# Last fox pair and early memory-head chunks: input load order, carry buffers, step placement and on-chip layout

A Trainium2 kernel in raw Bass, reviewed for correctness before it was run.

## The reference

~~~python
import jax, jax.numpy as jnp
from jax import lax
import numpy as np
D_MODEL = 1024
BATCH = 1
SEQ = 2048
DEPTH = 1
M_HEADS = 4
M_DH = D_MODEL // 8
M_W = M_HEADS * M_DH
M_CHUNK = 64
CONV_K = 4
F_HEADS = 8
F_DH = D_MODEL // 16
F_W = F_HEADS * F_DH
Q_BLOCK = 128
D_MIX = M_W + F_W
EPS = 1e-6
SPLITS = (M_W, M_W, M_W, M_W, M_W, M_HEADS, M_HEADS,
          F_W, F_W, F_W, F_W, F_HEADS)
SPLIT_IDX = [int(s) for s in np.cumsum(SPLITS)[:-1]]
D_IN = int(sum(SPLITS))
kernel_name = "hymba_mlstm_fox_adaln_layer"
def rms_norm(x, g):
    xf = x.astype(jnp.float32)
    y = xf * lax.rsqrt(jnp.mean(xf * xf, axis=-1, keepdims=True) + EPS)
    return (y * g.astype(jnp.float32)).astype(x.dtype)
def head_layer_norm(x, g):
    xf = x.astype(jnp.float32)
    mu = jnp.mean(xf, axis=-1, keepdims=True)
    var = jnp.mean((xf - mu) ** 2, axis=-1, keepdims=True)
    y = (xf - mu) * lax.rsqrt(var + EPS)
    y = y.reshape(x.shape[:-2] + (x.shape[-2] * x.shape[-1],))
    return (y * g.astype(jnp.float32)).astype(x.dtype)
def causal_depthwise_conv(x, w, b):
    rhs = w.reshape(CONV_K, 1, x.shape[-1])
    y = lax.conv_general_dilated(x, rhs.astype(x.dtype), window_strides=(1,),
                                 padding=[(CONV_K - 1, 0)],
                                 dimension_numbers=('NWC', 'WIO', 'NWC'),
                                 feature_group_count=x.shape[-1])
    return y + b
def mlstm_chunkwise(q, k, v, ig, lf):
    B, H, S, d = q.shape
    L = M_CHUNK
    NC = S // L
    def to_chunks(a):
        return jnp.moveaxis(a.reshape(a.shape[:2] + (NC, L) + a.shape[3:]), 2, 0)
    qc, kc, vc = to_chunks(q), to_chunks(k), to_chunks(v)
    ic = to_chunks(ig)
    bc = jnp.cumsum(to_chunks(lf), axis=-1)
    causal = jnp.tril(jnp.ones((L, L), dtype=bool))
    def step(carry, inp):
        C, n, m = carry
        qj, kj, vj, ij, bj = inp
        D = bj[..., :, None] - bj[..., None, :] + ij[..., None, :]
        D = jnp.where(causal, D, -jnp.inf)
        inter = bj + m[..., None]
        m_t = jnp.maximum(inter, jnp.max(D, axis=-1))
        w_inter = jnp.exp(inter - m_t)
        s = jnp.einsum('bhtd,bhsd->bhts', qj, kj) * jnp.exp(D - m_t[..., None])
        num = (w_inter[..., None] * jnp.einsum('bhtd,bhde->bhte', qj, C)
               + jnp.einsum('bhts,bhse->bhte', s, vj))
        den = w_inter * jnp.einsum('bhtd,bhd->bht', qj, n) + jnp.sum(s, axis=-1)
        h = num / jnp.maximum(jnp.abs(den), jnp.exp(-m_t))[..., None]
        bL = bj[..., -1]
        a = bL[..., None] - bj + ij
        m_new = jnp.maximum(bL + m, jnp.max(a, axis=-1))
        decay = jnp.exp(bL + m - m_new)
        ws = jnp.exp(a - m_new[..., None])
        C_new = decay[..., None, None] * C + jnp.einsum('bhs,bhsd,bhse->bhde', ws, kj, vj)
        n_new = decay[..., None] * n + jnp.einsum('bhs,bhsd->bhd', ws, kj)
        return (C_new, n_new, m_new), h
    init = (jnp.zeros((B, H, d, d), jnp.float32), jnp.zeros((B, H, d), jnp.float32),
            jnp.zeros((B, H), jnp.float32))
    _, hs = lax.scan(step, init, (qc, kc, vc, ic, bc))
    return hs.transpose(1, 0, 3, 2, 4).reshape(B, S, H, d)
def forgetting_attention(q, k, v, logf):
    B, H, S, d = q.shape
    NB = S // Q_BLOCK
    F = jnp.cumsum(logf, axis=-1)
    qb = q.reshape(B, H, NB, Q_BLOCK, d).transpose(2, 0, 1, 3, 4)
    Fb = F.reshape(B, H, NB, Q_BLOCK).transpose(2, 0, 1, 3)
    kpos = jnp.arange(S)
    scale = 1.0 / np.sqrt(d)
    def block(args):
        qi, Fi, i = args
        qpos = i * Q_BLOCK + jnp.arange(Q_BLOCK)
        logits = (jnp.einsum('bhqd,bhkd->bhqk', qi, k).astype(jnp.float32) * scale
                  + Fi[..., :, None] - F[..., None, :])
        logits = jnp.where(kpos[None, :] <= qpos[:, None], logits, -jnp.inf)
        p = jax.nn.softmax(logits, axis=-1)
        return jnp.einsum('bhqk,bhkd->bhqd', p.astype(v.dtype), v)
    out = lax.map(block, (qb, Fb, jnp.arange(NB)))
    return out.transpose(1, 0, 3, 2, 4).reshape(B, S, H, d)
def setup_inputs(seed: int = 0) -> dict:
    key = jax.random.key(seed)
    ks = jax.random.split(key, 16)
    f32 = jnp.float32
    x = jax.random.normal(ks[0], (BATCH, SEQ, D_MODEL), f32)
    c = jax.random.normal(ks[1], (BATCH, D_MODEL), f32)
    norm_g = 1.0 + 0.02 * jax.random.normal(ks[2], (DEPTH, D_MODEL), f32)
    w_ada = 0.5 * D_MODEL ** -0.5 * jax.random.normal(ks[3], (DEPTH, D_MODEL, 3 * D_MODEL), f32)
    b_ada = 0.02 * jax.random.normal(ks[4], (DEPTH, 3 * D_MODEL), f32)
    w_in = D_MODEL ** -0.5 * jax.random.normal(ks[5], (DEPTH, D_MODEL, D_IN), f32)
    conv_w = CONV_K ** -0.5 * jax.random.normal(ks[6], (DEPTH, CONV_K, 2 * M_W), f32)
    conv_b = 0.01 * jax.random.normal(ks[7], (DEPTH, 2 * M_W), f32)
    b_igate = 0.1 * jax.random.normal(ks[8], (DEPTH, M_HEADS), f32)
    b_fgate_m = (jnp.linspace(3.0, 6.0, M_HEADS, dtype=f32)[None, :]
                 + 0.1 * jax.random.normal(ks[9], (DEPTH, M_HEADS), f32))
    mlstm_norm_g = 1.0 + 0.02 * jax.random.normal(ks[10], (DEPTH, M_W), f32)
    b_fgate_f = (jnp.linspace(1.0, 5.0, F_HEADS, dtype=f32)[None, :]
                 + 0.1 * jax.random.normal(ks[11], (DEPTH, F_HEADS), f32))
    fox_qnorm_g = 1.0 + 0.02 * jax.random.normal(ks[12], (DEPTH, F_DH), f32)
    fox_knorm_g = 1.0 + 0.02 * jax.random.normal(ks[13], (DEPTH, F_DH), f32)
    w_out = D_MIX ** -0.5 * jax.random.normal(ks[14], (DEPTH, D_MIX, D_MODEL), f32)
    return {"x": x, "c": c, "norm_g": norm_g, "w_ada": w_ada, "b_ada": b_ada,
            "w_in": w_in, "conv_w": conv_w, "conv_b": conv_b, "b_igate": b_igate,
            "b_fgate_m": b_fgate_m, "mlstm_norm_g": mlstm_norm_g, "b_fgate_f": b_fgate_f,
            "fox_qnorm_g": fox_qnorm_g, "fox_knorm_g": fox_knorm_g, "w_out": w_out}
def reference(x, c, norm_g, w_ada, b_ada, w_in, conv_w, conv_b, b_igate, b_fgate_m,
              mlstm_norm_g, b_fgate_f, fox_qnorm_g, fox_knorm_g, w_out):
    B, S, _ = x.shape
    f32 = jnp.float32
    for l in range(DEPTH):
        mod = c @ w_ada[l] + b_ada[l]
        shift, scale, gate = jnp.split(mod, 3, axis=-1)
        h = rms_norm(x, norm_g[l]) * (1.0 + scale[:, None, :]) + shift[:, None, :]
        u = h @ w_in[l]
        (m_q, m_k, m_v, m_o, m_z, m_i, m_f,
         f_q, f_k, f_v, f_z, f_f) = jnp.split(u, SPLIT_IDX, axis=-1)
        qk = jax.nn.silu(causal_depthwise_conv(jnp.concatenate([m_q, m_k], axis=-1),
                                               conv_w[l], conv_b[l]))
        mq, mk = jnp.split(qk, 2, axis=-1)
        to_bhsd = lambda a, H, d: a.reshape(B, S, H, d).transpose(0, 2, 1, 3).astype(f32)
        mq = to_bhsd(mq, M_HEADS, M_DH)
        mk = to_bhsd(mk, M_HEADS, M_DH) * (1.0 / np.sqrt(M_DH))
        mv = to_bhsd(m_v, M_HEADS, M_DH)
        ig = (m_i.astype(f32) + b_igate[l].astype(f32)).transpose(0, 2, 1)
        lf = jax.nn.log_sigmoid(m_f.astype(f32) + b_fgate_m[l].astype(f32)).transpose(0, 2, 1)
        h_m = mlstm_chunkwise(mq, mk, mv, ig, lf)
        h_m = jax.nn.sigmoid(m_o.astype(f32)).reshape(B, S, M_HEADS, M_DH) * h_m
        y_m = head_layer_norm(h_m, mlstm_norm_g[l]).astype(x.dtype) * jax.nn.silu(m_z)
        fq = rms_norm(f_q.reshape(B, S, F_HEADS, F_DH), fox_qnorm_g[l]).transpose(0, 2, 1, 3)
        fk = rms_norm(f_k.reshape(B, S, F_HEADS, F_DH), fox_knorm_g[l]).transpose(0, 2, 1, 3)
        fv = f_v.reshape(B, S, F_HEADS, F_DH).transpose(0, 2, 1, 3)
        logf = jax.nn.log_sigmoid(f_f.astype(f32) + b_fgate_f[l].astype(f32)).transpose(0, 2, 1)
        h_f = forgetting_attention(fq, fk, fv, logf)
        y_f = h_f.reshape(B, S, F_W).astype(x.dtype) * jax.nn.silu(f_z)
        y = jnp.concatenate([y_m, y_f], axis=-1) @ w_out[l]
        x = x + gate[:, None, :] * y
    return x
_drawn_inputs = setup_inputs
def setup_inputs(seed=0):
    import zlib
    import numpy as np
    out = dict(_drawn_inputs(seed))
    spreads = {}
    factors = {'norm_g': 6.396,
     'b_ada': 2.937,
     'conv_b': 64.0,
     'b_igate': 64.0,
     'mlstm_norm_g': 29.023,
     'fox_qnorm_g': 8.0,
     'fox_knorm_g': 8.0}
    for name, (base, spread) in spreads.items():
        noise = np.random.default_rng([zlib.crc32(name.encode()), seed]).standard_normal(out[name].shape)
        drawn = base * np.exp(spread * noise) if base else spread * noise
        out[name] = __import__('jax').numpy.asarray(drawn.astype(out[name].dtype))
    for name, factor in factors.items():
        out[name] = (out[name] * factor).astype(out[name].dtype)
    return out
~~~

## The kernel before

This version passed the check below.

Parts that the change does not touch are left out, as marked.

~~~python
import math
from contextlib import ExitStack
import concourse.bass as bass
from concourse import mybir
F32 = mybir.dt.float32
F32R = mybir.dt.float32r
ALU = mybir.AluOpType
ACT = mybir.ActivationFunctionType
AX_X = mybir.AxisListType.X
P = 128
D_MODEL = 1024
SEQ = 2048
EPS = 1e-6
KT = D_MODEL // P
TT = SEQ // P
NB = 512
TB = SEQ // NB
M_HEADS, M_DH = 4, 128
F_HEADS, F_DH = 8, 64
M_W, F_W = M_HEADS * M_DH, F_HEADS * F_DH
CONV_K = 4
M_GATES = 5 * M_W
F_Q = M_GATES + 2 * M_HEADS
F_GATES = F_Q + 4 * F_W
D_IN = F_GATES + F_HEADS
M_TILES = 5 * M_W // P
F_TILES = 4 * F_W // P
U_TILES = M_TILES + F_TILES
HEADS_IN_TILE = P // F_DH
ADA_ROWS = (CONV_K + 1) * 2 * M_HEADS + 2 + M_HEADS
PARAM_ROWS = ADA_ROWS + 3 * KT
CHUNK = 128
CHUNKS = SEQ // CHUNK
A_FV, A_MV, A_MO, A_MQ, A_MK, A_MZ, A_FZ = (i * M_HEADS for i in range(7))
COL_G, COL_WS, COL_EM = range(3)
NORM_GAIN = (CONV_K + 1) * 2 * M_HEADS + 2
EXP_MAX = 88.0
MASKED = -1e30
EARLY_FROM = 147
ROW_I, ROW_F, ROW_FF = 0, 32, 64
ROW_LOW = 16
GATE_ROWS = ROW_FF + ROW_LOW + F_HEADS
def modulate_and_project(nc, block, a, scratch, keep, fox):
    with ExitStack() as ctx:
        def sb(name, shape, dt=F32):
            return ctx.enter_context(nc.sbuf_tensor("a_" + name, shape, dt))
        def sem(name):
            return ctx.enter_context(nc.semaphore("a_" + name))
        params, qk_gain = keep["params"], keep["qk_gain"]
        w_land, w_hi, w_lo = keep["w_in_land"], keep["w_in_hi"], keep["w_in_lo"]
        h_hi = sb("h_hi", [P, KT, SEQ], F32R)
        with nc.sbuf_tensor("a_ada_rows", [P, KT, SEQ], F32) as ada_land:
# ... lines 53 to 61 left out
        with ExitStack() as late:
            def lsb(name, shape, dt=F32):
                return late.enter_context(nc.sbuf_tensor("a1_" + name, shape, dt))
            w_gates = lsb("w_gates", [P, KT, GATE_ROWS], F32R)
            u_copy, work, stage = keep["u_copy"], keep["work"], keep["stage"]
            ps_u = late.enter_context(nc.psum_tensor("a1_ps_u", [P, 2, TB, NB], F32))
            RING = 4
            PIECES = ((0, 2), (2, 4), (4, 6), (6, 7), (7, 8))
            PAIRS_OF_TILES = TT // 2
            ring = [u_copy[:, 0], u_copy[:, 1], work[:, :], stage[:, 1]]
            ON_ACT = 2
# ... lines 73 to 75 left out
            G_PAIRS = NB // P // 2
# ... lines 77 to 125 left out
            FF, F, I = range(3)
            HC = M_HEADS * CHUNKS
# ... lines 128 to 170 left out
            G = M_HEADS
            LOADS = ((2, 3 * G - 2, F_Q + 2 * P), (3 * G, 2 * G, 2 * M_W), (5 * G, 2 * G, 0), (7 * G, G, 4 * M_W),
                     (8 * G, G, F_Q + 3 * F_W))
            NORM, TURN, CONV, SILU = 0, 2 * G, 5 * G, 7 * G
            END = 9 * G
            assert END == U_TILES and G % 2 == 0
            PARTS = [slice(0, (TB - 1) * NB), slice((TB - 1) * NB, SEQ)]
# ... lines 178 to 243 left out
            def _(pool):
# ... lines 245 to 273 left out
                pool.wait_ge(finished, 1 + 2)
                pool.dma_start(scratch["gate_rows"], stage[0:GATE_ROWS, 0, :]).then_inc(stored, 16)
                def store(out, j, sb_view):
                    pool.wait_ge(finished, j + 4)
# ... lines 278 to 293 left out
                for kind, row, heads in ((FF, ROW_FF, F_HEADS), (F, ROW_F, M_HEADS), (I, ROW_I, M_HEADS)):
                    for buf, first in ((pre, row), (pre_low, row + ROW_LOW)):
                        pool.dma_start(buf[0:heads * CHUNKS, kind, :], scratch["gate_rows"][first:first + heads, :].rearrange(
                            "h (c t) -> (h c) t", t=CHUNK)).then_inc(rows_loaded, 16)
                store_array(TURN + 1)
                store_array(TURN + 2)
                store_array(TURN + 3)
                pool.wait_ge(step["neg_sum_ready"], 1)
                pool.dma_start(as_rows("f_end"), neg_sum[:, CHUNK - 1:]).then_inc(ends_stored, 16)
                pool.wait_ge(step["b_ready"], 1)
                pool.dma_start(as_rows("b_end"), b_sum[:, CHUNK - 1:]).then_inc(ends_stored, 16)
                pool.wait_ge(step["local_ready"], 1)
                pool.dma_start(as_rows("g_end"), g_local[:, CHUNK - 1:]).then_inc(ends_stored, 16)
                pool.wait_ge(ends_stored, 3 * 16)
                pool.dma_start(m_ends[:, 0, :], scratch["b_end"]).then_inc(ends_loaded, 16)
# ... lines 309 to 312 left out
                pool.wait_ge(step["m_next_ready"], 1)
                pool.dma_start(scratch["m_prev"], m_next[:, 0:CHUNKS]).then_inc(carries_stored, 16)
                pool.wait_ge(step["f_next_ready"], 1)
                pool.dma_start(scratch["f_before"], f_next[:, 0:CHUNKS]).then_inc(carries_stored, 16)
                pool.wait_ge(carries_stored, 2 * 16)
                pool.dma_start(m_col[:, :], as_rows("m_prev")).then_inc(carries_loaded, 16)
                pool.dma_start(neg_before[:, :], as_rows("f_before")).then_inc(carries_loaded, 16)
                store_array(TURN + 6)
                pool.wait_ge(step["decay_ready"], 1)
                pool.dma_start(scratch["m_decay"], decay[:, :]).then_inc(gates_stored, 16)
                store_array(TURN + 7)
                pool.wait_ge(step["neg_all_ready"], 1)
                pool.dma_start(scratch["f_negF"].rearrange("h (c t) -> (h c) t", t=CHUNK), neg_all[:, :]
                               ).then_inc(gates_stored, 16)
                pool.wait_ge(step["g_max_ready"], 1)
                pool.dma_start(scratch["m_G"].rearrange("h (c t) -> (h c) t", t=CHUNK), g_max[:, :]).then_inc(gates_stored, 16)
                pool.wait_ge(step["exponentials"], 1)
                pool.dma_start(scratch["to_turn"], to_turn[:, :, :]).then_inc(gates_stored, 16)
                with pool.Fori(2 * G, END - TURN - 1) as n:
                    store(scratch["arrays"][bass.ds(n * P, P), :], n + TURN, stage[:, 0, :])
# ... lines 333 to 337 left out
            def _(dve):
# ... lines 339 to 348 left out
                dve.tensor_copy(c_cols[:, :], ps_h[0][:, 0:KT]).then_inc(c_ready, 1)
                def inverse(i):
                    dve.wait_ge(rms_ready, i + 1)
                    dve.reciprocal(rstd[:, 2 * i:2 * i + 2], rms[:, 2 * i:2 * i + 2]).then_inc(rstd_ready, 1)
# ... lines 353 to 549 left out
            def _(pe):
# ... lines 551 to 635 left out
                PER_TURN = 5 * KT // KT
# ... lines 637 to 670 left out
            def _(act):
# ... lines 672 to 734 left out
                for j in range(TURN, TURN + 2 * G):
# ... lines 736 to 743 left out
                    if j == TURN + 5:
                        act.wait_ge(step["decay_log"], 1)
                        act.activation(decay[:, :], decay[:, :], ACT.Exp).then_inc(step["decay_ready"], 1)
                    if j == TURN + 7:
                        act.wait_ge(step["exponents"], 2)
                        act.activation(to_turn[:, 1:3, :], to_turn[:, 1:3, :], ACT.Exp).then_inc(step["exponentials"], 1)
                act.preload_act_table(ACT.Sigmoid)
                with act.Fori(0, G // 2) as n:
# ... lines 752 to 776 left out
def load_fox_q(sp, scratch, fox, pair, J):
    sp.dma_start(fox["q"][J].bitcast(F32), scratch["qkT"][:, pair * P:(pair + 1) * P, J * NB:(J + 1) * NB].rearrange(
        "s p c -> p s c")).then_inc(fox["landed"][J], 16)
def load_fox_k(sp, scratch, fox, pair, c):
    rows = slice(F_W + pair * P, F_W + (pair + 1) * P)
    sp.dma_start(fox["k"][c].bitcast(F32), scratch["qkT"][:, rows, c * NB:(c + 1) * NB].rearrange(
        "s p c -> p s c")).then_inc(fox["landed"][c], 16)
def load_fox_neg_f(sp, scratch, fox, pair, c):
    sp.dma_start(fox["neg_f"][c], scratch["f_negF"][pair * HEADS_IN_TILE:(pair + 1) * HEADS_IN_TILE, c * NB:(c + 1) * NB]
                 .unsqueeze(0).broadcast_to([P, HEADS_IN_TILE, NB])).then_inc(fox["landed"][c], 16)
FOX_LANDED = 3 * 16
def load_fox_v(sp, scratch, fox, half, pair):
    cols = slice(half * SEQ // 2, (half + 1) * SEQ // 2)
    sp.dma_start(fox["v_tok"][:, :, :, :].rearrange("p t h d -> p (t h d)")[:, cols],
                 scratch["arrays"][(A_FV + pair) * P:(A_FV + pair + 1) * P, cols]).then_inc(fox["v_landed"][half], 16)
def fox_z(fox, pair, J):
    return fox["first_z"] if (pair, J) == (0, 0) else fox["gate_z"][:, J * NB:(J + 1) * NB]
def load_fox_z(sp, scratch, fox, pair, J):
    cols = slice(J * NB, (J + 1) * NB)
    sp.dma_start(fox_z(fox, pair, J), scratch["arrays"][(A_FZ + pair) * P:(A_FZ + pair + 1) * P, cols]
                 ).then_inc(fox["z_landed"][J == TB - 1], 16)
def forgetting_heads(nc, block, a, scratch, keep, fox, w_land):
    with ExitStack() as ctx:
        def sb(name, shape, dt=F32):
            return ctx.enter_context(nc.sbuf_tensor("f_" + name, shape, dt))
        def psum(name, shape):
            return ctx.enter_context(nc.psum_tensor("f_" + name, shape, F32))
        def sem(name):
            return ctx.enter_context(nc.semaphore("f_" + name))
        QT = NB // P
        GROUPS = TT // QT
        HP = HEADS_IN_TILE
        PAIRS = F_HEADS // HP
        SLOTS = 2
        T_BANKS = 3
        HI, LO = range(2)
        q_in, k_in, neg_f, v_tok, gate_z = (fox[name] for name in ("q", "k", "neg_f", "v_tok", "gate_z"))
        landed, v_landed, z_landed = fox["landed"], fox["v_landed"], fox["z_landed"]
        W_LAND = KT * D_MODEL
        BLOCK2 = (GROUPS - 1) * NB
        IN_W = W_LAND // BLOCK2
        REST = (HP * QT - IN_W) * BLOCK2
# ... lines 819 to 821 left out
        FIRST_HEAD = P * QT * (QT + 1) // 2
# ... lines 823 to 872 left out
        def columns_of(J, kt):
            return max(0, kt - QT * J) * P
        STEPS = [(n, J, kt) for n in range(PAIRS) for J in range(GROUPS) for kt in range(key_tiles(J))]
        CHUNKS_OF = [(n, J, r, c, NB if c < J else (r + 1) * P, c == J)
                     for n in range(PAIRS) for J in range(GROUPS) for r in range(QT) for c in range(J + 1)]
        PER_PAIR = len(STEPS) // PAIRS
        LAST_CHUNK = [m for m, chunk in enumerate(CHUNKS_OF) if chunk[-1]]
        assert len(CHUNKS_OF) == len(STEPS)
        INV_AT = 2
        WIDEST = SEQ + P
        USES = [use for n, J, kt in STEPS for use in
                [("probs", n, J, kt, 0), ("probs", n, J, kt, 1)] + ([("inverse", n, J, None, None)] if kt == INV_AT else [])]
        USE_OF = {use: u for u, use in enumerate(USES)}
        def on_vector(use):
            kind, n, J, kt, h = use
            return kind == "inverse" or (h == 1 and (J == GROUPS - 1 or kt % 2 == 1))
        TAKEN = []
        for use in USES:
            TAKEN.append(sum(on_vector(x) == on_vector(use) for x in USES[:len(TAKEN) + 1]))
# ... lines 892 to 900 left out
        POINTS = [(-1, QT), (2.5, 12), (8.5, 24), (18.5, 40)]
# ... lines 902 to 912 left out
        ROWS = [(m, (n, J, r, h, c * NB + width)) for m, (n, J, r, c, width, last) in enumerate(CHUNKS_OF) if last
# ... lines 914 to 923 left out
                    break
                here.append(row)
                at += 1
            EXPS.append(here)
        assert at == len(ROWS) and produced(-1) == QT
        memory = fox["memory"]
        ALL_STORED = [(y_stored[i], PAIRS * GROUPS // 2 * 16) for i in range(2)]
        @block.sync
        def _(sp):
            first_loads, load_late, load_carry, memory_rest = memory["sync"](sp)
            sp.wait_ge(after["u_psum"], U_TILES + 2)
            load_fox_v(sp, scratch, fox, 0, 0)
            sp.wait_ge(v_landed[0], 16)
            for c in range(2, GROUPS):
                load_fox_q(sp, scratch, fox, 0, c)
                load_fox_k(sp, scratch, fox, 0, c)
                if c == 3:
                    sp.wait_ge(after["stored"], (U_TILES + 2) * 16)
                load_fox_neg_f(sp, scratch, fox, 0, c)
                if c == 2:
                    for J in range(1, GROUPS):
                        load_fox_z(sp, scratch, fox, 0, J)
            load_fox_v(sp, scratch, fox, 1, 0)
            def store_y(n, J):
                sp.wait_ge(y_ready, group_index(n, J) + 1)
                sp.dma_start(scratch["yT"][n * P:(n + 1) * P, J * NB:(J + 1) * NB],
                             y_out[:, J % 2, :]).then_inc(y_stored[J % 2], 16)
            def all_logits_of(n, J):
                sp.wait_ge(s_used, HP * (n * PER_PAIR + sum(QT * (i + 1) for i in range(J + 1))))
            for n in range(PAIRS):
                more = n + 1 < PAIRS
                for J in range(2):
                    store_y(n, J)
# ... lines 957 to 961 left out
                    for J in range(3):
                        all_logits_of(n, J)
                        load_fox_q(sp, scratch, fox, n + 1, J)
                    all_logits_of(n, 3)
                    for c in range(GROUPS):
                        load_fox_k(sp, scratch, fox, n + 1, c)
                        load_fox_neg_f(sp, scratch, fox, n + 1, c)
                    load_fox_q(sp, scratch, fox, n + 1, 3)
                else:
                    all_logits_of(n, 3)
                    sp.wait_ge(diagonal_ready, PAIRS * GROUPS * (2 * QT - 1))
                    sp.wait_ge(t_psum, USE_OF["probs", n, 3, 0, 0])
                    first_loads()
                    sp.wait_ge(y_ready, group_index(n, 2) + 1)
                    sp.wait_ge(y_stored[0], (group_index(n, 0) // 2 + 1) * 16)
                    load_late(0, 0)
                    sp.wait_ge(t_psum, USE_OF["inverse", n, 3, None, None] + 1)
                    load_carry("m_decay", memory["carries"][0])
                    sp.dma_start(w_land[:, :, :], a["w_out"][0].rearrange("(k p) n -> p k n", p=P)).then_inc(w_landed, 16)
                store_y(n, 2)
                if more:
                    load_fox_z(sp, scratch, fox, n + 1, 2)
                    sp.wait_ge(pv_done, step_index(n, 3, TT // 2 - 1) + 1)
                    load_fox_v(sp, scratch, fox, 0, n + 1)
                store_y(n, 3)
                if more:
                    load_fox_z(sp, scratch, fox, n + 1, 3)
                    sp.wait_ge(pv_done, step_index(n, 3, TT - 1) + 1)
                    load_fox_v(sp, scratch, fox, 1, n + 1)
            memory_rest(ALL_STORED)
        @block.gpsimd
        def _(pool):
            pool.wait_ge(fox["mask_ready"], 1)
            for n in range(PAIRS):
                for J in range(GROUPS):
                    pool.wait_ge(landed[J], (n + 1) * FOX_LANDED)
                    for r in range(QT):
                        at = group_index(n, J) * QT + r
# ... lines 1000 to 1010 left out
            pool.wait_ge(s_used, HP * len(CHUNKS_OF))
            pool.wait_ge(t_psum, USE_OF["inverse", PAIRS - 1, GROUPS - 1, None, None] + 1)
            memory["gpsimd"](pool)
        @block.tensor
        def _(pe):
            def scores(m):
                n, J, r, c, width, last = CHUNKS_OF[m]
                if r == 0 and c == 0:
                    pe.wait_ge(landed[J], (n + 1) * FOX_LANDED)
                if m >= SLOTS:
                    pe.wait_ge(s_used, HP * (m - SLOTS + 1))
# ... lines 1022 to 1030 left out
            def turn(n, J, kt):
                for h in range(HP):
# ... lines 1033 to 1036 left out
                    for r in range(columns_of(J, kt) // P, QT):
                        ins = pe.transpose(ps_t[:, u % T_BANKS, r * P:(r + 1) * P],
                                           probs(n, J, h, r, slice(kt * P, (kt + 1) * P)), ident[:, :])
                    ins.then_inc(t_psum, 1)
                if kt == INV_AT:
                    u = USE_OF["inverse", n, J, None, None]
                    pe.wait_ge(wide_ready, group_index(n, J) + 1)
                    taken(pe, u - T_BANKS)
                    for r in range(QT):
                        ins = pe.transpose(ps_t[:, u % T_BANKS, r * P:(r + 1) * P],
                                           inv_wide[:, r].rearrange("p h d -> p (h d)"), ident[:, :])
                    ins.then_inc(t_psum, 1)
            def product(s, n, J, kt):
                for h in range(HP):
                    taken(pe, USE_OF["probs", n, J, kt, h])
                for half in range(2):
                    if kt == half * TT // 2 and J == kt // QT:
                        pe.wait_ge(v_landed[half], (n + 1) * 16)
                if kt == 0 and s:
                    pe.wait_ge(y_ready, group_index(n, J))
# ... lines 1057 to 1072 left out
            for s, step in enumerate(STEPS):
# ... lines 1074 to 1082 left out
                product(s, *step)
            pe.wait_ge(y_ready, PAIRS * GROUPS)
            memory_rest()
        @block.vector
        def _(dve):
# ... lines 1088 to 1105 left out
            def copies(s):
                n, J, kt = STEPS[s]
                for h in range(HP):
                    u = USE_OF["probs", n, J, kt, h]
                    if on_vector(USES[u]):
                        first = columns_of(J, kt)
                        dve.wait_ge(t_psum, u + 1)
                        if s >= 2:
                            dve.wait_ge(pv_done, s - 1)
# ... lines 1115 to 1122 left out
            def gate(n, J):
                u = USE_OF["inverse", n, J, None, None]
                dve.wait_ge(t_psum, u + 1)
                if (n, J) == (0, 0):
                    dve.wait_ge(z_landed[0], 16)
# ... lines 1128 to 1160 left out
        def _(act):
# ... lines 1162 to 1168 left out
            def copies(s):
                n, J, kt = STEPS[s]
                for h in range(HP):
                    u = USE_OF["probs", n, J, kt, h]
                    if not on_vector(USES[u]):
                        first = columns_of(J, kt)
                        act.wait_ge(t_psum, u + 1)
                        if s >= 2:
                            act.wait_ge(pv_done, s - 1)
# ... lines 1178 to 1189 left out
            for s in range(len(STEPS)):
# ... lines 1191 to 1199 left out
                memory_early(s)
            act.wait_ge(y_ready, PAIRS * GROUPS)
            memory_rest(w_landed, ALL_STORED)
def memory_buffers(nc):
    H, W = M_HEADS, M_DH + 1
    with ExitStack() as ctx:
        def sb(name, shape, dt=F32):
            return ctx.enter_context(nc.sbuf_tensor("m_" + name, shape, dt))
        def psum(name, shape):
            return ctx.enter_context(nc.psum_tensor("m_" + name, shape, F32))
        mem = {"w_hi": sb("w_hi", [P, KT, D_MODEL], F32R),
               "y": sb("y", [P, 2, KT, CHUNK]),
               "ones": sb("ones", [P, P]),
               "future": sb("future", [P, CHUNK]),
               "decay": sb("decay", [P, H, CHUNKS]),
               "o_in": sb("o_in", [P, 2, H, M_DH]),
               "gate": sb("gate", [P, D_MODEL])}
        sb("room_of_w_land", [P, KT, D_MODEL])
        small = {"v_in": [2, H, W], "state": [2, H, W], "scores": [H, CHUNK], "to_turn": [3, CHUNK], "m_prev": [H, CHUNKS],
                 "den": [2, H], "stats": [H, nc.vector.BN_STATS_DIM], "moments": [H, 2], "rstd": [H]}
        for name, shape in small.items():
            mem[name] = sb(name, [H * CHUNKS if name == "to_turn" else P] + shape)
        mem["result"] = sb("result", [P, 2, D_MODEL])
        for name in ("gated", "normed"):
            mem[name] = sb(name, [P, H, M_DH])
        for name in ("z_in", "g_max", "w_in", "diff", "q_w"):
            mem[name] = sb(name, [P, 2, H, CHUNK])
        mem["k_w"] = sb("k_w", [P, H, M_DH])
        for name in ("x_in", "update"):
            mem[name] = sb(name, [P, 2, D_MODEL])
        mem["w_lo"] = sb("w_lo", [P, KT, D_MODEL], F32R)
        mem["ps_m"] = psum("ps_m", [P, 3, NB])
        for name in ("ps_y", "ps_s", "ps_k"):
            mem[name] = psum(name, [P, H, CHUNK])
        mem["ps_out"] = psum("ps_out", [P, D_MODEL // NB, NB])
    return mem
def memory_heads_and_output(nc, ctx, a, scratch, keep, w_land, out, mem):
    def sem(name):
        return ctx.enter_context(nc.semaphore("m_" + name))
    H, W = M_HEADS, M_DH + 1
    ON = D_MODEL // NB
# ... lines 1241 to 1256 left out
    EARLY = 2
# ... lines 1258 to 1304 left out
    LOADS, LATE_LOADS = 5, 2
    def sync_parts(sp):
        def tile_rows(first, c):
            return scratch["arrays"][first * P:(first + H) * P, bass.ds(c * CHUNK, CHUNK)].rearrange("(h p) t -> p h t", p=P)
        def load(par, c):
            for buf, src in ((k_in[:, par], tile_rows(A_MK, c)), (q_in[:, par], tile_rows(A_MQ, c)),
                             (g_max[:, par], scratch["m_G"][:, bass.ds(c * CHUNK, CHUNK)].unsqueeze(0).broadcast_to(
                                 [P, H, CHUNK])),
                             (v_in[:, par, :, 0:M_DH], tile_rows(A_MV, c)), (o_in[:, par], tile_rows(A_MO, c))):
                sp.dma_start(buf, src).then_inc(landed[par], 16)
        def load_late(par, c):
            sp.dma_start(z_in[:, par], tile_rows(A_MZ, c)).then_inc(late_landed[par], 16)
            sp.dma_start(y[:, par, H:KT, :], scratch["yT"][:, bass.ds(c * CHUNK, CHUNK)].rearrange(
                "(k p) t -> p k t", p=P)).then_inc(late_landed[par], 16)
        def load_x(par, c):
            sp.dma_start(x_in[:, par, :], a["x"][0, bass.ds(c * CHUNK, CHUNK), :]).then_inc(x_landed[par], 16)
        def store(par, c):
            sp.wait_ge(added, c + 3)
            sp.dma_start(out[0, bass.ds(c * CHUNK, CHUNK), :], result[:, par, :]).then_inc(stored[par], 16)
        def load_carry(name, buf):
            sp.dma_start(buf[:, :, :], scratch[name].unsqueeze(0).broadcast_to([P, H, CHUNKS])).then_inc(rows_landed, 16)
        def first_loads():
            sp.dma_start(to_turn[:, :, :], scratch["to_turn"]).then_inc(turn_landed, 16)
            load(0, 0)
            load_carry("m_prev", m_prev)
            sp.dma_start(gate_sums, scratch["gate"]).then_inc(gate_landed, 16)
            sp.dma_start(gate[:, :], a["b_ada"][0:1, 2 * D_MODEL:].broadcast_to([P, D_MODEL])).then_inc(gate_landed, 16)
            load(1, 1)
        def reload(par, c):
            sp.wait_ge(state_ready, c)
            sp.wait_ge(hidden_ready, c)
            load(par, c)
            sp.wait_ge(y_split, c - 1)
            load_late(par, c)
        def main(fox_stored):
            load_late(1, 1)
            for par in range(2):
                load_x(par, par)
            for y_stored, count in fox_stored:
                sp.wait_ge(y_stored, count)
            reload(0, 2)
            with sp.Fori(0, CHUNKS // 2 - 2) as n:
                for par in range(2):
                    reload(1 - par, n * 2 + par + 3)
                    store(par, n * 2 + par)
                    load_x(par, n * 2 + par + 2)
            reload(1, CHUNKS - 1)
            for par in range(2):
                store(par, CHUNKS - 4 + par)
                load_x(par, CHUNKS - 2 + par)
            store(0, CHUNKS - 2)
            for b in range(ON):
                cols = slice(b * NB, (b + 1) * NB)
                sp.wait_ge(last_added, b + 1)
                sp.dma_start(out[0, SEQ - CHUNK:, cols], result[:, 1, cols]).then_inc(last_stored, 16)
            sp.wait_ge(stored[0], 16 + CHUNKS // 2 * 16)
            sp.wait_ge(stored[1], 16 + (CHUNKS // 2 - 1) * 16)
            sp.wait_ge(last_stored, ON * 16)
        return first_loads, load_late, load_carry, main
    def pool_main(pool):
        for buf, value in ((v_in[:, :, :, M_DH:W], 1.0), (ones[:, :], 1.0), (future[:, :], 0.0)):
            pool.memset(buf, value).then_inc(const_ready, 1)
        pool.wait_ge(const_ready, 3)
        pool.affine_select(out=future[:, :], in_=future[:, :], compare_op=ALU.is_ge, fill=MASKED, base=0,
                           pattern=[[1, CHUNK]], channel_multiplier=-1).then_inc(const_ready, 1)
        for par in range(2):
            pool.sem_inc(stored[par], 16)
        def weigh(par, c):
# ... lines 1373 to 1388 left out
    def tensor_parts(pe):
        def columns():
            pe.wait_ge(turn_landed, 16)
            HC = H * CHUNKS
# ... lines 1393 to 1395 left out
            ins.then_inc(cols_psum, 1)
        def gate_rows():
            pe.wait_ge(const_ready, 4)
            pe.wait_ge(gate_landed, 2 * 16)
            for b in range(ON):
                ins = pe.matmul(ps_gate[:, b * NB:(b + 1) * NB], ones[:, :], gate_sums[:, b * NB:(b + 1) * NB],
                                start=True, stop=True)
            ins.then_inc(gate_psum, 1)
        def score(par, n, c=None):
            pe.wait_ge(landed[par], (n + 1) * LOADS * 16)
            for h in range(H):
                ins = pe.matmul(bank(c, ps_s)[:, h, :], k_in[:, par, h, :], q_in[:, par, h, :], start=True, stop=True)
            ins.then_inc(s_psum, 1)
        def keys(par, c=None):
            if c is not None:
                pe.wait_ge(scores_ready, c + 1)
# ... lines 1412 to 1444 left out
                        ins.then_inc(projected, 1)
                    if k in between:
                        between[k]()
        def early(s):
            if s == EARLY_FROM:
                columns()
            if s == EARLY_FROM + 1:
                pe.wait_ge(cols_ready, 1)
                score(0, 0, 0)
                gate_rows()
            if s == EARLY_FROM + 3:
                keys(0, 0)
                pe.wait_ge(gate_ready, 1)
            if s == EARLY_FROM + 4:
                products(0, 0)
            if s == EARLY_FROM + 7:
                turn(0)
            if s == EARLY_FROM + 9:
                pe.wait_ge(y_ready, 1)
                score(1, 0, 1)
            if s == EARLY_FROM + 10:
                keys(1, 1)
        def chunk_after(par, c, n, paced=False):
            products(par, c)
            def following():
                score(1 - par, n)
                keys(1 - par)
            project(1 - par, c - 1, {1: following, 5: lambda: turn(c)}, paced=paced)
        def main():
            chunk_after(1, 1, 1, True)
            chunk_after(0, 2, 1)
# ... lines 1476 to 1482 left out
    def vector_parts(dve):
# ... lines 1484 to 1487 left out
        def begin():
            dve.memset(state[:, 0], 0.0).then_inc(state_zero, 1)
            dve.sem_inc(hidden_ready, 1)
            dve.sem_inc(out_taken, 1)
# ... lines 1492 to 1500 left out
        def differences(par, n, c):
            dve.wait_ge(landed[par], (n + 1) * LOADS * 16)
            g_col = keep["gate_cols"][:, COL_G, :, bass.ds(c, 1)].broadcast_to([P, H, CHUNK])
            dve.tensor_sub(diff[:, par], g_col, g_max[:, par]).then_inc(diff_ready, 1)
            dve.wait_ge(diff_ready, c + 1)
            dve.scalar_tensor_tensor(out=diff[:, par], in0=diff[:, par], scalar=0.0,
                                     in1=future[:, :].unsqueeze(1).broadcast_to([P, H, CHUNK]),
                                     op0=ALU.min, op1=ALU.add).then_inc(masked, 1)
        def weighted_keys(par, c):
            dve.wait_ge(k_psum, c + 1)
            ws_col = keep["gate_cols"][:, COL_WS, :, bass.ds(c, 1)].broadcast_to([P, H, CHUNK])
            dve.tensor_mul(k_w[:, :, :], bank(c, ps_k)[:, :, :], ws_col).then_inc(kw_ready, 1)
        def weighted_scores(par, c):
            dve.wait_ge(weights_ready, c + 1)
            dve.wait_ge(s_psum, c + 1)
            dve.tensor_mul(scores[:, :, :], bank(c, ps_s)[:, :, :], diff[:, par]).then_inc(scores_ready, 1)
        def divide(par, c):
            em = keep["gate_cols"][:, COL_EM, :, bass.ds(c, 1)].rearrange("p (b h) o -> p b (h o)", b=2)
# ... lines 1519 to 1538 left out
        def moments_of(c):
# ... lines 1540 to 1547 left out
            ins.then_inc(moments_ready, 1)
        def normalize(c):
            dve.wait_ge(rstd_ready, c + 1)
            for h in range(H):
                ins = dve.tensor_scalar(normed[:, h, :], gated[:, h, :], moments[:, h, 0:1], rstd[:, h:h + 1],
                                        ALU.subtract, ALU.mult)
            ins.then_inc(normed_ready, 1)
        def gate_heads(par, n, c):
            dve.wait_ge(y_psum, c + 1)
            dve.wait_ge(late_landed[par], (n + 1) * LATE_LOADS * 16)
# ... lines 1558 to 1561 left out
            ins.then_inc(y_ready, 1)
        def low_part(par, c):
            dve.wait_ge(yhi_ready, c + 1)
            dve.tensor_sub(y_lo[:, par], y[:, par], y_hi[:, par].bitcast(F32)).then_inc(y_split, 1)
        def residual(par, c):
            dve.wait_ge(projected, c + 1)
            dve.wait_ge(added, c + 1)
            dve.tensor_mul(update[:, par, :], ps_out[:, :, :].rearrange("p b n -> p (b n)"), gate[:, :]
                           ).then_inc(out_taken, 1)
        def early(s):
            if s == EARLY_FROM:
                begin()
                differences(0, 0, 0)
            if s == EARLY_FROM + 1:
                weighted_scores(0, 0)
                dve.wait_ge(gate_psum, 1)
                dve.tensor_add(gate[:, :], ps_gate, gate[:, :]).then_inc(gate_ready, 1)
            if s == EARLY_FROM + 3:
                weighted_keys(0, 0)
            if s == EARLY_FROM + 4:
                divide(0, 0)
                carry(0, 0)
                moments_of(0)
            if s == EARLY_FROM + 5:
                differences(1, 0, 1)
            if s == EARLY_FROM + 6:
                normalize(0)
            if s == EARLY_FROM + 7:
                gate_heads(0, 0, 0)
            if s == EARLY_FROM + 8:
                low_part(0, 0)
            if s == EARLY_FROM + 9:
                weighted_scores(1, 1)
            if s == EARLY_FROM + 10:
                weighted_keys(1, 1)
        def chunk(par, c, n, following):
            divide(par, c)
            carry(par, c)
            moments_of(c)
            if following:
                differences(1 - par, *following)
                weighted_keys(1 - par, following[1])
                weighted_scores(1 - par, following[1])
            normalize(c)
            gate_heads(par, n, c)
            low_part(par, c)
        def main():
            low_weights(range(KT))
            dve.wait_ge(gate_ready, 1)
# ... lines 1611 to 1627 left out
    def scalar_parts(act):
# ... lines 1629 to 1631 left out
        def carried_weight(par, n, c):
            act.wait_ge(landed[par], (n + 1) * LOADS * 16)
            for h in range(H):
                ins = act.activation(w_in[:, par, h, :], g_max[:, par, h, :], ACT.Exp,
                                     bias=m_prev[:, h, bass.ds(c, 1)], scale=-1.0)
            ins.then_inc(win_ready, 1)
        def weights(par, c):
            act.wait_ge(masked, c + 1)
            act.activation(diff[:, par], diff[:, par], ACT.Exp).then_inc(weights_ready, 1)
        def root(c):
            act.wait_ge(moments_ready, c + 1)
            act.activation(rstd[:, :], moments[:, :, 1], ACT.Ln, bias=keep["eps"][:, 0:1]).then_inc(log_ready, 1)
            act.wait_ge(log_ready, c + 1)
            act.activation(rstd[:, :], rstd[:, :], ACT.Exp, scale=-0.5).then_inc(rstd_ready, 1)
        def high(par, n, c):
            act.wait_ge(y_ready, c + 1)
            act.wait_ge(late_landed[par], (n + 1) * LATE_LOADS * 16)
            act.activation(y_hi[:, par], y[:, par], ACT.Copy).then_inc(yhi_ready, 1)
        def early(s):
            if s == EARLY_FROM:
                act.wait_ge(rows_landed, 2 * 16)
                carried_weight(0, 0, 0)
                weights(0, 0)
                carried_weight(1, 0, 1)
            if s == EARLY_FROM + 5:
                root(0)
                weights(1, 1)
            if s == EARLY_FROM + 7:
                high(0, 0, 0)
        def main(w_landed, fox_stored):
            act.wait_ge(w_landed, 16)
            high_weights(range(6))
            for y_stored, count in fox_stored:
                act.wait_ge(y_stored, count)
            high_weights(range(6, KT))
            with act.Fori(0, CHUNKS // 2 - 1) as n:
                for par in (1, 0):
                    c = n * 2 + 2 - par
# ... lines 1670 to 1678 left out
_INS = ["x", "c", "norm_g", "w_ada", "b_ada", "w_in", "conv_w", "conv_b", "b_igate", "b_fgate_m",
        "mlstm_norm_g", "b_fgate_f", "fox_qnorm_g", "fox_knorm_g", "w_out"]
def layer(nc, a, out):
    def dram(name, shape):
        return nc.dram_tensor("scratch_" + name, shape, F32).ap()
# ... lines 1684 to 1699 left out
    with ExitStack() as ctx:
        keep = {
            "params": ctx.enter_context(nc.sbuf_tensor("params", [P, PARAM_ROWS], F32)),
            "gate_cols": ctx.enter_context(nc.sbuf_tensor("gate_cols", [P, 3, M_HEADS, CHUNKS], F32)),
            "eps": ctx.enter_context(nc.sbuf_tensor("eps", [P, 1], F32)),
            "qk_gain": ctx.enter_context(nc.sbuf_tensor("qk_gain", [P, 2 * M_HEADS], F32)),
        }
        for name in ("param_landed", "stored"):
            keep[name] = ctx.enter_context(nc.semaphore(name))
        keep["w_in_land"] = ctx.enter_context(nc.sbuf_tensor("w_in_land", [P, 2, KT, P], F32))
        for name in ("w_in_hi", "w_in_lo"):
            keep[name] = ctx.enter_context(nc.sbuf_tensor(name, [P, 2, KT, P], F32R))
        fox = {"landed": [ctx.enter_context(nc.semaphore(f"fox_landed{i}")) for i in range(TB)]}
        keep["ident"] = ctx.enter_context(nc.sbuf_tensor("ident", [P, P], F32))
        mem = memory_buffers(nc)
        with ExitStack() as outer:
            def osb(name, shape, dt=F32):
                return outer.enter_context(nc.sbuf_tensor(name, shape, dt))
# ... lines 1718 to 1722 left out
            with nc.sbuf_tensor("k_1", [P, 2, NB], F32R) as k_1:
# ... lines 1724 to 1732 left out
            fox["z_landed"] = [outer.enter_context(nc.semaphore(f"z_landed{i}")) for i in range(2)]
            modulate_and_project(nc, block, a, scratch, keep, fox)
            w_land = outer.enter_context(nc.sbuf_tensor("w_land", [P, KT, D_MODEL], F32))
# ... lines 1736 to 1740 left out
            fox["v_landed"] = [outer.enter_context(nc.semaphore(f"v_landed{i}")) for i in range(2)]
            fox["memory"] = memory_heads_and_output(nc, outer, a, scratch, keep, w_land, out, mem)
            forgetting_heads(nc, block, a, scratch, keep, fox, w_land)
def kernel(**inputs):
# ... lines 1745 to 1750 left out
    for name in _INS:
        arr = _np.ascontiguousarray(inputs[name])
        arrays["in_" + name] = arr
        aps[name] = nc.dram_tensor("in_" + name, arr.shape, _mybir.dt.from_np(arr.dtype), kind="ExternalInput").ap()
    out = nc.dram_tensor("out_0", (1, SEQ, D_MODEL), F32, kind="ExternalOutput").ap()
# ... lines 1756 to 1759 left out
~~~

## The change

The change smooths the hand-over from the forgetting-attention heads to the mLSTM heads. The two carry tables `decay` and `m_prev` move to a slot past every attention buffer, so they load earlier in the last pair, and `decay` no longer waits for its final inverse transpose. The sync queue paces the first attention loads and the early memory loads with waits, and prefetches chunk 2 before the attention ends. The early memory steps are spread over slightly later attention steps, and two group-2 rows may now be exponentiated in one step.

~~~diff
--- before.py
+++ after.py
@@ -36,8 +36,9 @@
 NORM_GAIN = (CONV_K + 1) * 2 * M_HEADS + 2
 EXP_MAX = 88.0
 MASKED = -1e30
 EARLY_FROM = 147
+TAIL = 1544
 ROW_I, ROW_F, ROW_FF = 0, 32, 64
 ROW_LOW = 16
 GATE_ROWS = ROW_FF + ROW_LOW + F_HEADS
 def modulate_and_project(nc, block, a, scratch, keep, fox):
@@ -878,9 +879,9 @@
         PER_PAIR = len(STEPS) // PAIRS
         LAST_CHUNK = [m for m, chunk in enumerate(CHUNKS_OF) if chunk[-1]]
         assert len(CHUNKS_OF) == len(STEPS)
         INV_AT = 2
-        WIDEST = SEQ + P
+        WIDEST = 2 * BLOCK2
         USES = [use for n, J, kt in STEPS for use in
                 [("probs", n, J, kt, 0), ("probs", n, J, kt, 1)] + ([("inverse", n, J, None, None)] if kt == INV_AT else [])]
         USE_OF = {use: u for u, use in enumerate(USES)}
         def on_vector(use):
@@ -929,22 +930,24 @@
         memory = fox["memory"]
         ALL_STORED = [(y_stored[i], PAIRS * GROUPS // 2 * 16) for i in range(2)]
         @block.sync
         def _(sp):
-            first_loads, load_late, load_carry, memory_rest = memory["sync"](sp)
+            first_loads, load_late, load_carry, load_again, memory_rest = memory["sync"](sp)
             sp.wait_ge(after["u_psum"], U_TILES + 2)
             load_fox_v(sp, scratch, fox, 0, 0)
-            sp.wait_ge(v_landed[0], 16)
             for c in range(2, GROUPS):
                 load_fox_q(sp, scratch, fox, 0, c)
                 load_fox_k(sp, scratch, fox, 0, c)
                 if c == 3:
                     sp.wait_ge(after["stored"], (U_TILES + 2) * 16)
                 load_fox_neg_f(sp, scratch, fox, 0, c)
                 if c == 2:
-                    for J in range(1, GROUPS):
-                        load_fox_z(sp, scratch, fox, 0, J)
+                    sp.wait_ge(landed[c], FOX_LANDED)
+                    load_fox_z(sp, scratch, fox, 0, 1)
+            sp.wait_ge(landed[3], FOX_LANDED)
             load_fox_v(sp, scratch, fox, 1, 0)
+            for J in range(2, GROUPS):
+                load_fox_z(sp, scratch, fox, 0, J)
             def store_y(n, J):
                 sp.wait_ge(y_ready, group_index(n, J) + 1)
                 sp.dma_start(scratch["yT"][n * P:(n + 1) * P, J * NB:(J + 1) * NB],
                              y_out[:, J % 2, :]).then_inc(y_stored[J % 2], 16)
@@ -967,19 +970,21 @@
                         load_fox_k(sp, scratch, fox, n + 1, c)
                         load_fox_neg_f(sp, scratch, fox, n + 1, c)
                     load_fox_q(sp, scratch, fox, n + 1, 3)
                 else:
+                    for name, buf in zip(("m_decay", "m_prev"), memory["carries"]):
+                        load_carry(name, buf)
                     all_logits_of(n, 3)
                     sp.wait_ge(diagonal_ready, PAIRS * GROUPS * (2 * QT - 1))
                     sp.wait_ge(t_psum, USE_OF["probs", n, 3, 0, 0])
                     first_loads()
                     sp.wait_ge(y_ready, group_index(n, 2) + 1)
                     sp.wait_ge(y_stored[0], (group_index(n, 0) // 2 + 1) * 16)
                     load_late(0, 0)
-                    sp.wait_ge(t_psum, USE_OF["inverse", n, 3, None, None] + 1)
-                    load_carry("m_decay", memory["carries"][0])
                     sp.dma_start(w_land[:, :, :], a["w_out"][0].rearrange("(k p) n -> p k n", p=P)).then_inc(w_landed, 16)
                 store_y(n, 2)
+                if not more:
+                    load_again(0, 2)
                 if more:
                     load_fox_z(sp, scratch, fox, n + 1, 2)
                     sp.wait_ge(pv_done, step_index(n, 3, TT // 2 - 1) + 1)
                     load_fox_v(sp, scratch, fox, 0, n + 1)
@@ -1210,13 +1215,12 @@
         mem = {"w_hi": sb("w_hi", [P, KT, D_MODEL], F32R),
                "y": sb("y", [P, 2, KT, CHUNK]),
                "ones": sb("ones", [P, P]),
                "future": sb("future", [P, CHUNK]),
-               "decay": sb("decay", [P, H, CHUNKS]),
                "o_in": sb("o_in", [P, 2, H, M_DH]),
                "gate": sb("gate", [P, D_MODEL])}
         sb("room_of_w_land", [P, KT, D_MODEL])
-        small = {"v_in": [2, H, W], "state": [2, H, W], "scores": [H, CHUNK], "to_turn": [3, CHUNK], "m_prev": [H, CHUNKS],
+        small = {"v_in": [2, H, W], "state": [2, H, W], "scores": [H, CHUNK], "to_turn": [3, CHUNK],
                  "den": [2, H], "stats": [H, nc.vector.BN_STATS_DIM], "moments": [H, 2], "rstd": [H]}
         for name, shape in small.items():
             mem[name] = sb(name, [H * CHUNKS if name == "to_turn" else P] + shape)
         mem["result"] = sb("result", [P, 2, D_MODEL])
@@ -1227,8 +1231,11 @@
         mem["k_w"] = sb("k_w", [P, H, M_DH])
         for name in ("x_in", "update"):
             mem[name] = sb(name, [P, 2, D_MODEL])
         mem["w_lo"] = sb("w_lo", [P, KT, D_MODEL], F32R)
+        sb("room_of_probs_other", [P, TAIL])
+        for name in ("decay", "m_prev"):
+            mem[name] = sb(name, [P, H, CHUNKS])
         mem["ps_m"] = psum("ps_m", [P, 3, NB])
         for name in ("ps_y", "ps_s", "ps_k"):
             mem[name] = psum(name, [P, H, CHUNK])
         mem["ps_out"] = psum("ps_out", [P, D_MODEL // NB, NB])
@@ -1325,25 +1332,31 @@
             sp.dma_start(buf[:, :, :], scratch[name].unsqueeze(0).broadcast_to([P, H, CHUNKS])).then_inc(rows_landed, 16)
         def first_loads():
             sp.dma_start(to_turn[:, :, :], scratch["to_turn"]).then_inc(turn_landed, 16)
             load(0, 0)
-            load_carry("m_prev", m_prev)
+            sp.wait_ge(landed[0], LOADS * 16)
             sp.dma_start(gate_sums, scratch["gate"]).then_inc(gate_landed, 16)
             sp.dma_start(gate[:, :], a["b_ada"][0:1, 2 * D_MODEL:].broadcast_to([P, D_MODEL])).then_inc(gate_landed, 16)
+            sp.wait_ge(gate_landed, 2 * 16)
             load(1, 1)
-        def reload(par, c):
+            sp.wait_ge(landed[1], LOADS * 16)
+        def load_again(par, c):
             sp.wait_ge(state_ready, c)
             sp.wait_ge(hidden_ready, c)
             load(par, c)
+        def reload_late(par, c):
             sp.wait_ge(y_split, c - 1)
             load_late(par, c)
+        def reload(par, c):
+            load_again(par, c)
+            reload_late(par, c)
         def main(fox_stored):
             load_late(1, 1)
             for par in range(2):
                 load_x(par, par)
             for y_stored, count in fox_stored:
                 sp.wait_ge(y_stored, count)
-            reload(0, 2)
+            reload_late(0, 2)
             with sp.Fori(0, CHUNKS // 2 - 2) as n:
                 for par in range(2):
                     reload(1 - par, n * 2 + par + 3)
                     store(par, n * 2 + par)
@@ -1359,9 +1372,9 @@
                 sp.dma_start(out[0, SEQ - CHUNK:, cols], result[:, 1, cols]).then_inc(last_stored, 16)
             sp.wait_ge(stored[0], 16 + CHUNKS // 2 * 16)
             sp.wait_ge(stored[1], 16 + (CHUNKS // 2 - 1) * 16)
             sp.wait_ge(last_stored, ON * 16)
-        return first_loads, load_late, load_carry, main
+        return first_loads, load_late, load_carry, load_again, main
     def pool_main(pool):
         for buf, value in ((v_in[:, :, :, M_DH:W], 1.0), (ones[:, :], 1.0), (future[:, :], 0.0)):
             pool.memset(buf, value).then_inc(const_ready, 1)
         pool.wait_ge(const_ready, 3)
@@ -1450,20 +1463,20 @@
                 columns()
             if s == EARLY_FROM + 1:
                 pe.wait_ge(cols_ready, 1)
                 score(0, 0, 0)
-                gate_rows()
             if s == EARLY_FROM + 3:
                 keys(0, 0)
+                gate_rows()
+            if s == EARLY_FROM + 5:
                 pe.wait_ge(gate_ready, 1)
-            if s == EARLY_FROM + 4:
                 products(0, 0)
-            if s == EARLY_FROM + 7:
+            if s == EARLY_FROM + 8:
                 turn(0)
-            if s == EARLY_FROM + 9:
+            if s == EARLY_FROM + 10:
                 pe.wait_ge(y_ready, 1)
                 score(1, 0, 1)
-            if s == EARLY_FROM + 10:
+            if s == EARLY_FROM + 11:
                 keys(1, 1)
         def chunk_after(par, c, n, paced=False):
             products(par, c)
             def following():
@@ -1573,27 +1586,26 @@
                 begin()
                 differences(0, 0, 0)
             if s == EARLY_FROM + 1:
                 weighted_scores(0, 0)
+            if s == EARLY_FROM + 3:
+                weighted_keys(0, 0)
                 dve.wait_ge(gate_psum, 1)
                 dve.tensor_add(gate[:, :], ps_gate, gate[:, :]).then_inc(gate_ready, 1)
-            if s == EARLY_FROM + 3:
-                weighted_keys(0, 0)
-            if s == EARLY_FROM + 4:
+            if s == EARLY_FROM + 5:
                 divide(0, 0)
                 carry(0, 0)
                 moments_of(0)
-            if s == EARLY_FROM + 5:
+            if s == EARLY_FROM + 7:
+                normalize(0)
+            if s == EARLY_FROM + 8:
+                gate_heads(0, 0, 0)
+            if s == EARLY_FROM + 9:
+                low_part(0, 0)
                 differences(1, 0, 1)
-            if s == EARLY_FROM + 6:
-                normalize(0)
-            if s == EARLY_FROM + 7:
-                gate_heads(0, 0, 0)
-            if s == EARLY_FROM + 8:
-                low_part(0, 0)
-            if s == EARLY_FROM + 9:
+            if s == EARLY_FROM + 10:
                 weighted_scores(1, 1)
-            if s == EARLY_FROM + 10:
+            if s == EARLY_FROM + 11:
                 weighted_keys(1, 1)
         def chunk(par, c, n, following):
             divide(par, c)
             carry(par, c)
@@ -1651,14 +1663,15 @@
             if s == EARLY_FROM:
                 act.wait_ge(rows_landed, 2 * 16)
                 carried_weight(0, 0, 0)
                 weights(0, 0)
+            if s == EARLY_FROM + 6:
+                root(0)
+            if s == EARLY_FROM + 8:
+                high(0, 0, 0)
+            if s == EARLY_FROM + 9:
                 carried_weight(1, 0, 1)
-            if s == EARLY_FROM + 5:
-                root(0)
                 weights(1, 1)
-            if s == EARLY_FROM + 7:
-                high(0, 0, 0)
         def main(w_landed, fox_stored):
             act.wait_ge(w_landed, 16)
             high_weights(range(6))
             for y_stored, count in fox_stored:
~~~

## The check

The check is the build for the chip, then a run in the instruction-level simulator with its race detector on. The run must end, and the outputs must be finite and agree with the reference within bounds. The ways it can end:

A. it passes
B. a data race: two accesses to the same memory (SBUF, PSUM or DRAM) that nothing orders, a PSUM bank conflict among them
C. a semaphore race: a wait that different increments can meet, or an increment or clear that is not ordered with a wait and can change what the wait sees
D. deadlock or hang: instructions wait on each other for ever, whether the build finds the cycle, the simulator stops, or the run times out
E. NaN or inf turns up in an output or on the way
F. wrong values: finite, but they differ from the reference by more than the check allows
G. a read of memory that was never written or still holds another tile's data, or an access out of bounds
H. the build refuses the kernel: no space, an operand or instruction that the hardware rules do not allow, or a check of the builder such as low-precision accumulation
I. the chip stops the program with an error

## The review, before the run

**Overlay of memory and attention buffers (least trusted).** `memory_buffers` closes its own `ExitStack`, so its tensors share addresses with what `outer` allocates next. Only sizes and order keep the two layouts compatible. `sb("room_of_w_land", [P, KT, D_MODEL])` reserves 8192 floats, exactly the size of `w_land`. `gate` lies directly before it and `v_in` directly after it.

All three are live together. `first_loads` fills `gate` and `v_in`, SP then loads `w_out` into `w_land`, and the weight split reads it later in `main`. The room must therefore start exactly where `w_land` starts.

- Before: 8192 (`w_hi`) + 2048 (`y`) + 128 + 128 + 64 (`decay`) + 1024 (`o_in`) + 1024 (`gate`) = 12608.
- After, without `decay`: 12544. The room ends at 20736, not 20800.

Nothing in the diff moves the real `w_land`. The old version passed, so `w_land` should still be at 12608..20800. `v_in[:, 0, 0, 0:64]` then shares its bytes with `w_land[:, 7, 960:1024]`.

SP waits for `landed[0]` before it issues the `w_land` DMA, so those two writes are ordered. Nothing orders that DMA against PE's read of `v_in` in `products(0, 0)`. `load_again(0, 2)` also rewrites `v_in[:, 0]` with no wait on `w_landed`.

**`o_in` moves too.** It now starts at 10496, the old place of `decay`. The old code filled that place only after `sp.wait_ge(t_psum, USE_OF["inverse", n, 3, None, None] + 1)`. Pool fills its neighbours `ones` and `future` after the same wait. `o_in` is loaded in `first_loads`, before that point. If attention data lives there until the inverse, this is a second unordered overlap. The owner of that range is in omitted lines.

**Tail.** The old `w_lo` end moves down by 128 floats. `TAIL` = 1544 puts `decay` near 46280 floats. With about 6544 floats below, the layout ends near 52950 of 53248, so it fits. Whether 1544 clears the other probability buffer cannot be seen.

**`w_land` without the inverse wait.** `BLOCK2` = 1536 is a group-2 row. The remaining wait `USE_OF["probs", n, 3, 0, 0]` covers all group-2 transposes, so dropping the other wait looks safe for the attention data itself.

**Carry loads.** Two DMAs give `rows_landed` 32, and ACT waits for `2 * 16`. This needs `memory["carries"]` to hold both buffers; indexing it with `[0]` suggests it does.

**Prefetch of chunk 2.** `load_again(0, 2)` precedes `store_y(n, 3)`. If `state_ready >= 2` needed chunk 1, there would be a cycle. DVE runs `low_weights` first, which needs ACT's last weights, and those need `ALL_STORED`. The neighbouring `hidden_ready` has an initial increment, and `y_split` uses `c - 1`, so count 2 probably means chunk 0. The initial increment of `state_ready` is not visible.

**Early steps.** `EARLY_FROM + 11` = 158 is below the 160 steps.
- PE `gate_rows` at +3 meets DVE's wait at +3, and `products` at +5 follows `gate_ready`.
- ACT `root` at +6 precedes `normalize` at +7.
- `high` at +8 precedes `low_part` at +9.
- `differences(1, 0, 1)` and `weights(1, 1)` meet at +9, before `weighted_scores` at +10.
- `keys` writes `ps_y` or `ps_k`, PSUM banks apart from the gate's in `ps_m`, so moving `gate_rows` behind `keys` adds no bank conflict.

**Fox loads.** `landed[2]` and `landed[3]` each receive three DMAs, 48 = `FOX_LANDED`. Removing the `v_landed[0]` wait loses no ordering, because PE still waits for it. The z loads only move later.

**`WIDEST` = 3072.** It appears to admit two group-2 rows (at most 2 × 1536) per step, and still one group-3 row (2 × 1664 is too wide). This leaves a small risk of a stall. The arithmetic itself is unchanged.

Chances: A 23%, B 55%, C 3%, D 9%, E 1%, F 4%, G 2%, H 3%, I 0%.

Forecast: B.

## The result

The version failed with a data race.

~~~text
RaceCondition: Single-core race (core 0)
WRITE(f_probs_other) without proper synchronization with prior op WRITE(m_decay) that updates m_rows_landed to 16, but this WRITE only waited on m_rows_landed >= 0. The prior op is SDMA packets on HWDGE queue of SP (qSPDynamicHW) engines 0,1,2,3,4,5,6,7,8,9,10,11,12,13,14,15 (#147 on engine 0).
Prior Instruction I-2677 :  SP DMACopy out=[dt.float32@m_decay_set:[[64, 128], [1, 64]]] in=[dt.float32@scratch_m_decay_set:[[0, 128], [1, 64]]] queue=qSPDynamicHW mode=Copy oob_is_err=True cce_op=AluOpType.bypass single_packet=False ant_dge_precooked=True  update:S[m_rows_landed]+=16
Current Instruction I-8773 : DVE TENSOR_TENSOR_REDUCE_ADD_MAX out=[dt.float32@f_probs_other_set+7680:[[8192, 128], [1, 512]], dt.float32@part_max_set+127:[[128, 128], [1, 1]]] in=[dt.float32@f_ps_s_set+1536:[[2048, 128], [1, 512]], dt.float32@work_set+512:[[2048, 128], [1, 512]], -1000000000000000000000000000000, 1] isa_opcode=174 verify=True op_name=TENSOR_TENSOR_REDUCE_ADD_MAX rd1_en=True subdim=0 shape=CustomDveShape.TTSS imm2=0.0 row=1 perf_max=0 stateful=False 
~~~

## The repair

A later version passed the same check. Against the failing version:

~~~diff
--- before.py
+++ after.py
@@ -1210,22 +1210,23 @@
     with ExitStack() as ctx:
         def sb(name, shape, dt=F32):
             return ctx.enter_context(nc.sbuf_tensor("m_" + name, shape, dt))
         def psum(name, shape):
             return ctx.enter_context(nc.psum_tensor("m_" + name, shape, F32))
         mem = {"w_hi": sb("w_hi", [P, KT, D_MODEL], F32R),
                "y": sb("y", [P, 2, KT, CHUNK]),
                "ones": sb("ones", [P, P]),
                "future": sb("future", [P, CHUNK]),
+               "room_of_inverse": sb("room_of_inverse", [P, H, CHUNKS]),
                "o_in": sb("o_in", [P, 2, H, M_DH]),
                "gate": sb("gate", [P, D_MODEL])}
         sb("room_of_w_land", [P, KT, D_MODEL])
-        small = {"v_in": [2, H, W], "state": [2, H, W], "scores": [H, CHUNK], "to_turn": [3, CHUNK],
+        small = {"v_in": [2, H, W], "state": [2, H, W], "scores": [H, CHUNK], "to_turn": [3, CHUNK], "room_of_neg_f": [H, CHUNKS],
                  "den": [2, H], "stats": [H, nc.vector.BN_STATS_DIM], "moments": [H, 2], "rstd": [H]}
         for name, shape in small.items():
             mem[name] = sb(name, [H * CHUNKS if name == "to_turn" else P] + shape)
         mem["result"] = sb("result", [P, 2, D_MODEL])
         for name in ("gated", "normed"):
             mem[name] = sb(name, [P, H, M_DH])
         for name in ("z_in", "g_max", "w_in", "diff", "q_w"):
             mem[name] = sb(name, [P, 2, H, CHUNK])
         mem["k_w"] = sb("k_w", [P, H, M_DH])
~~~

## Which parts matter

Each of these was run through the same check:

- only the part of the repair at lines 1219 to 1219 (from `"o_in": sb("o_in", [P, 2, H, M_DH]),`) of the failing version: failed with a data race, as before
- only the part of the repair at lines 1222 to 1222 (from `small = {"v_in": [2, H, W], "state": [2, H, W], "scores": [H, CHUNK], `) of the failing version: failed with a data race, as before

## Why

**The two accesses.** The tool names a DMA into `m_decay` (64 floats per partition) and a DVE write into `f_probs_other`, columns 7680 to 8191 of a row of 8192. That write is the last 512 floats of the buffer. The tensors have different names, so the conflict means that they share SBUF addresses.

**Why nothing orders them.** The change issues the carry loads in the last pair, before `all_logits_of(n, 3)`, behind no wait that covers the attention's last writes to that memory. Each increments `m_rows_landed`. The DVE instruction takes logits from `f_ps_s` and never waits on that semaphore, which is "only waited on m_rows_landed >= 0". The early load is sound only if `decay` lies clear of every attention buffer still in use. That was the purpose of `sb("room_of_probs_other", [P, TAIL])`.

**Why they overlap.** `memory_buffers` is a running sum of sizes, and `TAIL = 1544` is counted from the end of `w_lo`. The same change took `decay` out from before `o_in` and `m_prev` out from after `to_turn`. Each is H × CHUNKS = 4 × 16 = 64 floats. Everything from `o_in` on therefore moved down 64, and everything after `to_turn` moved down 128, the end of `w_lo` included.

Let X be the start of `decay` in the failing version and E the end of `f_probs_other`. The message requires X < E. The repair puts `decay` at X + 128 with `TAIL` unchanged and passes, so E ≤ X + 128. The new home of `decay` began at most 128 floats short.

**The repair.** `room_of_inverse` (64) and `room_of_neg_f` (64) fill the two holes and push the tail up by exactly 128. No wait is added. The two buffers become disjoint, which cures the fault rather than silencing the check. A DVE wait on `m_rows_landed` would have ordered the pair, but the logits would still have overwritten a table that the memory heads read later.

**Which lines matter.** Both. Restoring only line 1219 puts `o_in`, `gate`, the `w_land` room and everything up to `to_turn` back at the old offsets, yet the check still fails with a data race. So a shortfall of 64 floats after `to_turn` is enough by itself. Restoring only line 1222 also fails. That version too has the tail 64 short, and the room for `w_land` is still displaced.

**No part in it.** The repair leaves `WIDEST`, the early-step numbers, the paced loads, `load_again` and the `w_land` DMA as they were, and passes.

**Not settled.** The messages of the two partial runs are not printed, so they may name other buffers than the first run did. If both name this overlap, then E > X + 64. The exact address of `f_probs_other` stands in left-out lines. The displaced `o_in` and the `w_land`/`v_in` overlap may be further races in the failing version; the tool stopped at its first report. The name `room_of_inverse` fits attention data lying under `o_in`, but no run isolates it. Raising `TAIL` by 128 alone would separate the reported pair (not run) and would leave those displacements in place.

## On a chip

It would do harm: the DVE would put attention logits over the decay table after the DMA landed, or the DMA would put decay values into a probability row, and wrong numbers would be expected to follow. This rests on the code and on the Trainium skill (SBUF — State Buffer), by which DMA and engines reach SBUF through separate ports, so neither holds the other back. Not run on a chip.

## The review in hindsight

The letter and the root were right. The deciding step was to treat the two layouts as compatible only through "sizes and order" and to add up the offsets once `decay` and `m_prev` had left the middle of the list.

The victim it ranked first was not the one reported. It trusted least the `w_land`/`v_in` overlap. The run with only line 1219 puts that room back in place and still fails, so that overlap was not the only fault, and no run shows whether it races at all.

On the reported place the review wrote "The old `w_lo` end moves down by 128 floats" and then "Whether 1544 clears the other probability buffer cannot be seen." The address of `f_probs_other` is indeed in left-out lines. Still, two facts in the diff made this the likelier first report: `TAIL` is counted from that moved end, and the early load rests on that clearance alone, with no wait that covers the attention's later writes.

## What to carry to other kernels

When two layouts share memory only because their sizes add up, taking a buffer out of the middle moves every later one. Recompute all later offsets, and every padding constant counted from them, before trusting a place to be clear. A load moved earlier because its buffer is "past everything" is protected by that address alone, so compare the address with the end of each buffer still in use. If the loaded data must outlive the other writer, a wait that makes the other writer follow the load does not save that data; look for separate memory, or for a later load that waits until the other buffer's last use is over.
